# A change to a kernel

A Trainium2 kernel in raw Bass. Each change is traced through the code before it is run; then its result is given, and at the end why.

## The inputs

From the reference program:

~~~python
D_MODEL = 1024
BATCH = 1
SEQ = 512
DEPTH = 1
HG_HEADS = 4
HG_KDIM = 128
HG_VDIM = 128
HG_KWIDTH = HG_HEADS * HG_KDIM
HG_WIDTH = HG_HEADS * HG_VDIM
DA_HEADS = 4
DA_HEAD_DIM = 64
DA_WIDTH = DA_HEADS * 2 * DA_HEAD_DIM
MIX_WIDTH = HG_WIDTH + DA_WIDTH
IN_SIZES = (HG_KWIDTH, HG_KWIDTH, HG_WIDTH, HG_WIDTH, DA_WIDTH, DA_WIDTH, DA_WIDTH)
IN_WIDTH = sum(IN_SIZES)
D_FF = -(-8 * D_MODEL // (3 * 256)) * 256
CHUNK = 64
Q_BLOCK = 128
EPS = 1e-6
N_MOD = 6
HEAD_DIM = 64
NSA_HEADS = 8
NSA_KV_GROUPS = 2
NSA_REP = NSA_HEADS // NSA_KV_GROUPS
SB_HEADS = 8
CMP_BLOCK = 32
CMP_STRIDE = 16
CMP_HIDDEN = 2 * HEAD_DIM
SEL_BLOCK = 64
SEL_TOPK = 8
WINDOW = 512
SEL_Q_CHUNK = 64
D_FF_2 = -(-8 * D_MODEL // (3 * 256)) * 256
RMS_EPS = 1e-6
NEG_INF = -1e30
FORCE_PRIORITY = 1e4
ATTN_SCALE = 1.0 / math.sqrt(HEAD_DIM)
NSA_Q_DIM = NSA_HEADS * HEAD_DIM
NSA_KV_DIM = 6 * NSA_KV_GROUPS * HEAD_DIM
NSA_GATE_DIM = 3 * NSA_HEADS
SB_QKV_DIM = 3 * SB_HEADS * HEAD_DIM
def setup_inputs(seed=0):
    out = dict(first_inputs(seed))
    for name, value in second_inputs(seed + 1).items():
        if name != "x":
            out[name + "_2"] = value
    return out
def setup_inputs(seed=0):
    import zlib
    import numpy as np
    out = dict(_drawn_inputs(seed))
    spreads = {}
    factors = {'b_ada': 4.121,
     'norm1_w': 7.383,
     'hgrn_gnorm_w': 8.0,
     'diff_lambda_q1': 4.001,
     'diff_lambda_k1': 64.0,
     'diff_lambda_q2': 64.0,
     'diff_subln_w': 64.0,
     'norm2_w': 8.0,
     'cmp_pos_k_2': 200.0,
     'cmp_pos_v_2': 23.843,
     'diff_lambda_k2': 8.0}
    for name, (base, spread) in spreads.items():
        noise = np.random.default_rng([zlib.crc32(name.encode()), seed]).standard_normal(out[name].shape)
        drawn = base * np.exp(spread * noise) if base else spread * noise
        out[name] = __import__('jax').numpy.asarray(drawn.astype(out[name].dtype))
    for name, factor in factors.items():
        out[name] = (out[name] * factor).astype(out[name].dtype)
    return out
~~~

## The kernel

This version passes the check below. Parts that the changes do not touch are left out, as marked.

~~~python
from contextlib import ExitStack
import concourse.bass as bass
from concourse import mybir
F32 = mybir.dt.float32
F32R = mybir.dt.float32r
I32 = mybir.dt.int32
ALU = mybir.AluOpType
ACT = mybir.ActivationFunctionType
AX_X = mybir.AxisListType.X
ds = bass.ds
P = 128
T = 512
# ... lines 13 to 34 left out
U1, H1, Y1 = 1, 1, 1
# ... lines 36 to 38 left out
def plan():
    order = [
        Phase("in1", 4, 2, 2, 0), Phase("a1", 7, 2, 2, 0), Phase("da1", 1, 6, 6, 0),
# ... lines 42 to 48 left out
        ph.u0, ph.a0, ph.d0 = u, a, d
        u, a, d = u + ph.iters * ph.units, a + ph.iters * ph.act, d + ph.iters * ph.dve
    return {ph.name: ph for ph in order}, u
def build(nc, t_in, out):
    PH, UNITS = plan()
    ctx = ExitStack()
    with ctx:
# ... lines 56 to 69 left out
        wraw = at("wraw", [P, 2, KT * P])
        wh = at("wh", [P, 2, KT * P], F32R)
        wl = at("wl", [P, 2, KT * P], F32R)
# ... lines 73 to 201 left out
        w_in = [sem("w_in0"), sem("w_in1")]
        w_hi, w_split = sem("w_hi"), sem("w_split")
        unit_done = sem("unit_done")
# ... lines 205 to 242 left out
        W = {n: wview(n) for n in ("w_in", "w_out", "w_ffn_gate", "w_ffn_up", "w_ffn_down", "w_in_2",
# ... lines 244 to 247 left out
        def unit_source(name, i, c, snap):
            def ds(first, n):
                return bass.ds(first if isinstance(first, int) else snap(first), n)
            if name in TILES:
                tile = TILES[name][i * PH[name].units + c]
                return W["w_in"][:, :, tile * P:(tile + 1) * P], KT, P
# ... lines 254 to 294 left out
        RIDE = {"in1": [(i, i + 1, 0, 8) for i in range(4)],
                "a1": [(i, i + 1, 0, 12) for i in range(6)] + [(6, 7, None, 0)],
                "ff1": [(0, 2, 0, 22), (2, 22, 1, -2)], "down1": [(0, 4, 1, 20)]}
        MOD0 = {"in1": 8, "a1": 12, "ff1": 22, "down1": 44}
        TILES = {"in1": [4, 0, 5, 6, 7, 8, 1, 9], "a1": [2, 10, 3, 11, 16, 20, 12, 13, 14, 15, 24, 17, 21, 25],
# ... lines 300 to 304 left out
        A1_UNITS, SLOTS = len(TILES["a1"]), 8 * HEADS1
# ... lines 306 to 309 left out
        SPLIT_AT = {slot_of(KT * n - 1) + 1 if n else 0: n for n in range(A1_UNITS)}
# ... lines 311 to 341 left out
        def _(sp):
            def load_unit(ph, i, c):
# ... lines 344 to 346 left out
                dst = wraw[:, slot, 0:nk * P].rearrange("p (k f) -> p k f", k=nk)[:, :, 0:n]
                if not (isinstance(u, int) and u < 2):
                    sp.wait_ge(w_split, u - 1)
                sp.dma_start(dst, src).then_inc(w_in[slot], 16)
# ... lines 351 to 403 left out
            gemm("a1")
# ... lines 405 to 548 left out
        def _(pe):
            def passes(bank, slot, nk, rh, rl, k0, first, last, tiles=None):
                for k in range(nk):
                    if tiles is not None:
                        pe.wait_ge(tiles[0], tiles[1] + k + 1)
                    a = wh[:, slot, k * P:(k + 1) * P]
                    b = wl[:, slot, k * P:(k + 1) * P]
# ... lines 556 to 558 left out
                mm.then_inc(unit_done, 1)
            def passes_both(banks, slots, rh, rl, n_before, before_tile=None):
                for k in range(KT):
# ... lines 562 to 564 left out
                    for bank, slot in zip(banks, slots):
                        a = wh[:, slot, k * P:(k + 1) * P]
                        b = wl[:, slot, k * P:(k + 1) * P]
# ... lines 568 to 570 left out
                        if k == KT - 1:
                            mm.then_inc(unit_done, 1)
            def take(ph, i, c):
                pe.wait_ge(w_split, i * ph.units + (ph.u0 + c + 1))
# ... lines 575 to 693 left out
            nc.tensor.transpose(B[6][:, 0:P], v1[:], ident[:]).then_inc(unit_done, U1)
# ... lines 695 to 711 left out
            def a1_slot(p):
                ph = PH["a1"]
                for n, k in (divmod(x, KT) for x in range(SLOT_END[p - 1] if p else 0, SLOT_END[p])):
# ... lines 715 to 718 left out
                    a = wh[:, slot, k * P:(k + 1) * P]
                    nc.tensor.matmul(bank[:], a, uh[:, k, :], start=(k == 0), stop=False)
                    nc.tensor.matmul(bank[:], a, ul[:, k, :], start=False, stop=False)
                    mm = nc.tensor.matmul(bank[:], wl[:, slot, k * P:(k + 1) * P], uh[:, k, :], start=False,
                                          stop=(k == KT - 1))
                    if k == KT - 1:
                        mm.then_inc(unit_done, 1)
# ... lines 726 to 832 left out
            def fill1(m, second):
# ... lines 834 to 846 left out
                for k, p in (divmod(x, 3) for x in (range(cut, m1) if second else range(m0, cut))):
                    mm = nc.tensor.matmul(B[1][:], (wl if p == 2 else wh)[:, slot, k * P:(k + 1) * P],
                                          (rl if p == 1 else rh)[:, k, :], start=(k == 0 and p == 0),
                                          stop=(3 * k + p == end - 1))
                if second and m1 == end:
                    mm.then_inc(unit_done, 1)
# ... lines 853 to 961 left out
            def fill(m, second):
# ... lines 963 to 971 left out
                for k, p in (divmod(x, 3) for x in (range(cut, m1) if second else range(m0, cut))):
                    mm = nc.tensor.matmul(B[1][:], (wl if p == 2 else wh)[:, slot, k * P:(k + 1) * P],
                                          (ul if p == 1 else uh)[:, k, :], start=(k == 0 and p == 0),
                                          stop=(k == KT - 1 and p == 2))
                if second and m1 == 3 * KT:
                    mm.then_inc(unit_done, 1)
# ... lines 978 to 1089 left out
        def _(act):
# ... lines 1091 to 1115 left out
            def drain(name, dst, col0, func, part=None):
                ph = PH[name]
                def body(i, m, chunk):
                    for c in range(2):
                        act.wait_ge(unit_done, i * 2 + (ph.u0 + c + 1) + U1)
                        A(dst[:, ds(i * 2 + (col0 + c), 1), :].rearrange("p a t -> p (a t)"),
                          B[(ph.u0 + c) % 2][:], func).then_inc(drain_a, 1)
                    if m is not None:
                        mod_drain(m, chunk, i + MOD0[name])
                over(act, name, body, part=part)
            def residual_squares(name, k, scale=None):
                ph = PH[name]
                for t in range(KT):
                    act.wait_ge(drain_v, ph.d0 + t + 1)
                    square(k, t, SQ_ROOT if scale is None else scale[:, t:t + 1])
                    if scale is not None:
                        raw_square(t)
                    if name in RIDE and t % 2:
                        mod_drain(1, RIDE[name][0][3] + t // 2, t // 2 + MOD0[name])
            def final_squares(k):
                ph = PH["down2"]
                for t in range(KT):
                    act.wait_ge(drain_v, ph.d0 + t + 1)
                    square(k, t)
                    if t < KT - 1:
                        if t >= 2:
                            act.wait_ge(o_t, t - 1)
                        A(resw[:, t % 2], res[:, t, :], ACT.Copy, scale=vt2[:, NORM_F + t:NORM_F + t + 1]).then_inc(o_n, 1)
                    if t:
                        act.wait_ge(o_t, t)
                        A(outb[:, :, (t - 1) * P:t * P], B[2 + (t - 1) % 2][:].rearrange("p (j f) -> p j f", j=NT),
                          ACT.Copy).then_inc(o_c, 1)
            def ffn(name, base):
                ph = PH[name]
                def body(i, m, chunk):
                    act.wait_ge(unit_done, i * 2 + (ph.u0 + 1) + U1)
                    A(sg[:, 0], B[0][:], ACT.Silu).then_inc(drain_a, 1)
                    act.wait_ge(h_ok, i + (base + H1 + 1))
                    A(hh[:, ds(i, 1), :].rearrange("p a t -> p (a t)"), hf[:, 0], ACT.Copy).then_inc(hh_ok, 1)
                    if m is not None:
                        mod_drain(m, chunk, i + MOD0[name])
                over(act, name, body)
            act.wait_ge(ct_in, 32)
            A(sc_c[:], ct[:], ACT.Silu).then_inc(setup_a, 1)
            nc.scalar.preload_act_table(ACT.Sqrt)
            act.wait_ge(const_ok, 5)
            for j in range(NT):
                act.wait_ge(x_in[j], 16)
                if j:
                    act.wait_ge(x_ms, j)
                A(tn[:, 0:2], xin[:, j, :].rearrange("p (a f) -> p a f", a=2), ACT.Square, scale=SQ_ROOT,
                  accum_out=xms[:, j:j + 1]).then_inc(x_ms, 1)
            act.wait_ge(x_ms, NT)
            A(std, xms, ACT.Sqrt, bias=epst).then_inc(x_std, 1)
            act.wait_ge(n_col, 1)
            for j in range(NT):
                A(xn[:, j, :], xin[:, j, :], ACT.Copy, scale=rcol[:, j:j + 1]).then_inc(x_norm, 1)
            for k in range(KT):
                act.wait_ge(y_turned, k + 1)
                A(yt[:, k, :], B[k % 4][:], ACT.Copy).then_inc(y_kept, 1)
            act.wait_ge(vecT, 1)
            A(vt1[:], B[6][:, 0:P], ACT.Copy)
            A(vt2[:], B[6][:, P:2 * P], ACT.Copy).then_inc(vecT_out, 1)
            act.wait_ge(y_kept, KT)
            for g_, (a, b) in enumerate(PAIRS):
                act.wait_ge(gain0_ok, g_ + 1)
                for t in range(a, b):
                    if t >= 4:
                        act.wait_ge(n_ul, t - 3)
                    A(tn[:, t % 4], yt[:, t, :], ACT.Identity, bias=mod1[:, t:t + 1], scale=gain[:, 0, t:t + 1])
                    A(uh[:, t, :], yt[:, t, :], ACT.Identity, bias=mod1[:, t:t + 1],
                      scale=gain[:, 0, t:t + 1]).then_inc(n_uh, 1)
            def a1_drain(n):
                ph = PH["a1"]
                act.wait_ge(unit_done, ph.u0 + n + 1 + U1)
                A(p1[:, TILES["a1"][n], :], B[(ph.u0 + n) % 2][:], ACT.Copy).then_inc(drain_a, 1)
            def log_decay(h):
                act.wait_ge(g_k, h + 1)
                A(ff[:], ff[:], ACT.Ln).then_inc(g_ln, 1)
            def exp_level(h, lv):
                act.wait_ge(g_x, 9 * h + lv + 1)
                if lv < 7:
                    m = LEVELS[lv]
                    xv = xx[:, lv % 2].rearrange("p (n c) -> p n c", c=2 * m)
                    A(xv[:, :, m:2 * m], xv[:, :, m:2 * m], ACT.Exp)
                    A(xv[:, :, 0:m], xv[:, :, 0:m], ACT.Exp, scale=-1.0).then_inc(g_e, 1)
# ... lines 1202 to 1208 stand in the diff
                    mod_drain(0, MOD_AT[p], MOD_AT[p], B[3])
            for n, tile in enumerate(TILES["in1"]):
                act.wait_ge(unit_done, PH["in1"].u0 + n + 1 + U1)
                A(p1[:, tile, :], B[(PH["in1"].u0 + n) % 2][:],
                  ACT.Sigmoid if 4 <= tile < 8 else ACT.Copy).then_inc(drain_a, 1)
                if n % 2 and n < 8:
                    mod_drain(0, 8 + n // 2, 8 + n // 2)
                if n == 1:
                    act.wait_ge(setup_v, 5)
                    A(lsc[:, 4:12], lsc[:, 4:12], ACT.Exp)
                    A(lsc[:, 20:22], lsc[:, 20:22], ACT.Exp).then_inc(setup_a, 1)
                if n == 5:
                    log_decay(0)
                if n == 6:
                    exp_level(0, 0)
            for h in range(HEADS1):
                act.wait_ge(g_turn, 2 * h + 1)
                A(vtm[:], B[3][:], ACT.Copy).then_inc(g_turned, 1)
                for lv in range(1, 8):
                    exp_level(h, lv)
                    drains_of_slot(8 * h + lv - 1)
                drains_of_slot(8 * h + 7)
                exp_level(h, 8)
                if h + 1 < HEADS1:
                    log_decay(h + 1)
                act.wait_ge(g_turn, 2 * h + 2)
                A(kht[:], B[3][:], ACT.Copy).then_inc(g_turned, 1)
                if h + 1 < HEADS1:
                    exp_level(h + 1, 0)
                else:
                    a1_drain(A1_UNITS - 1)
                    for n in range(HEADS1):
                        A(p1[:, 12 + n, :], p1[:, 12 + n, :], ACT.Silu).then_inc(silu_ok, 1)
                act.wait_ge(g_o, h + 1)
                A(p1[:, 8 + h, :], B[2][:], ACT.Copy)
                for c in range(NT):
                    if h or c:
                        act.wait_ge(ss_ok, 4 * h + c)
                    mm = A(junk[:, 0:P], B[2][:, c * P:(c + 1) * P], ACT.Square,
                           scale=SQ_SCALE, accum_out=ssh[:, 4 * h + c:4 * h + c + 1])
                    mm.then_inc(ss_ok, 1)
            nc.scalar.preload_act_table(ACT.Sqrt)
            act.wait_ge(rs_ok, 2)
            A(rsh[:, 0:16], ssh[:, 0:16], ACT.Sqrt, bias=epst, scale=SQ_BACK / P).then_inc(rs_ok, 1)
            def da_exps(m):
                i = m % NT
                act.wait_ge(m_ok, m + 1)
                for ab in range(2):
                    c = 2 * i + ab
                    z = z1[2 * (m % 3) + ab][:, 0:ZLEN[i]]
                    A(z, z, ACT.Exp, bias=nmx[:, c:c + 1], scale=SCALE,
                      accum_out=sums[:, c:c + 1]).then_inc(e_ok, 1)
            def da_taken(m):
                i = m % NT
                act.wait_ge(t_ok, m + 1)
                if m >= 2:
                    act.wait_ge(pv_ok, m - 1)
                A(wt1[m % 2][:, 0:ZLEN[i]], B[2 + m % 2][:, 0:ZLEN[i]], ACT.Copy).then_inc(wt_ok, 1)
            def output_squares(h):
                act.wait_ge(o_clamped, h + 1)
                for c in range(NT):
                    act.wait_ge(ss_ok, 16 + 4 * h + c)
                    A(junk1[:, 0:P], clamped[:, c * P:(c + 1) * P], ACT.Square, scale=SQ_SCALE,
                      accum_out=ssh[:, 16 + 4 * h + c:17 + 4 * h + c]).then_inc(ss_ok, 1)
            for m in range(DA_TILES_N + 3):
                if m - 1 in HG_AT:
                    h = HG_AT[m - 1]
                    act.wait_ge(mx_f, h + 1)
                    A(mixh[:, h, :], p1[:, 12 + h, :], ACT.Copy).then_inc(mx_h, 1)
                if m >= 6 and m % NT == 2:
                    h = m // NT - 1
                    act.wait_ge(pv_ok, 4 * h + 4)
                    A(p1[:, 24 + h, :], B[0][:], ACT.Copy).then_inc(o_kept, 1)
                if m in V_AT:
                    h = V_AT[m]
                    act.wait_ge(v_turn, h + 1)
                    A(vd1[:, h % 2], spare(m)[:], ACT.Copy).then_inc(v_turned, 1)
                if m in SUM_AT:
                    mod_drain(0, SUM_AT[m], SUM_AT[m], spare(m))
                if m < DA_TILES_N:
                    da_exps(m)
                if 2 <= m < DA_TILES_N + 2:
                    da_taken(m - 2)
                if m >= 7 and m % NT == 3:
                    output_squares(m // NT - 1)
                if m < 12 and m % 2:
                    n = m // 2
                    act.wait_ge(unit_done, PH["da1"].u0 + n + 1 + U1)
                    A(p1[:, TILES["da1"][n], :], B[1][:], ACT.Copy).then_inc(drain_a, 1)
            nc.scalar.preload_act_table(ACT.Sqrt)
            output_squares(HEADS1 - 1)
            act.wait_ge(rs_ok, 5)
            A(rsh[:, 16:32], ssh[:, 16:32], ACT.Sqrt, bias=epst, scale=SQ_BACK / P).then_inc(rs_ok, 1)
            for h in range(HEADS1):
                act.wait_ge(mx_f, HEADS1 + h + 1)
                A(mixh[:, HEADS1 + h, :], p1[:, 16 + h, :], ACT.Copy).then_inc(mx_h, 1)
            nc.scalar.preload_act_table(ACT.Sqrt)
            residual_squares("out1", 1)
            norm_std(1)
            act.wait_ge(wf_ok, 2)
            A(wfs[:], wfs[:], ACT.Sqrt).then_inc(wf_ok, 1)
            norm_u(1, mod1[:, 24:32])
# ... lines 1311 to 1317 left out
            for c in range(2):
                bank = B[(ph.u0 + c) % 2]
                act.wait_ge(unit_done, ph.u0 + c + 1 + U1)
                for g_ in range(GROUPS):
                    A(kds[0:64, c, g_, :], bank[64 * g_:64 * g_ + 64, :], ACT.Copy)
                    mm = A(kds[64:128, c, g_, 0:T - 1], bank[64 * g_:64 * g_ + 64, 1:T], ACT.Copy)
# ... lines 1324 to 1326 left out
            drain("qa2", qa, 0, ACT.Copy, part=(0, 1))
# ... lines 1328 to 1332 left out
            for r in range(REP):
                mm = A(hcr[:, :, r, :], hc[:, 1], ACT.Copy)
            mm.then_inc(c_hg, 1)
            drain("qa2", qa, 0, ACT.Copy, part=(1, 2))
            act.wait_ge(c_kv, 1)
            A(kc[:], B[2][:, 0:GROUPS * CPAD].rearrange("p (g n) -> p g n", g=GROUPS), ACT.Copy).then_inc(c_kvc, 1)
            A(vc[:], B[3][:, 0:P].rearrange("p (g d) -> p g d", g=GROUPS), ACT.Copy).then_inc(c_kvc, 1)
            def kv_drain(c):
                ph = PH["kv2"]
                bank, part = B[(ph.u0 + c) % 2], KV_PARTS[c]
                act.wait_ge(unit_done, ph.u0 + c + 1 + U1)
                if part in (2, 4):
                    for g_ in range(GROUPS):
                        for half in range(2):
                            mm = A(kdup[64 * half:64 * half + 64, part // 2 - 1, g_, :],
                                   bank[64 * g_:64 * g_ + 64, :], ACT.Copy)
                elif part in (3, 5):
                    mm = A(vswT[:, part // 2 - 1, :], bank[:], ACT.Copy)
# ... lines 1351 to 1353 left out
            def take_tile(n):
                act.wait_ge(v2_turn, n + 1)
                bank = B[2 + n % 2]
                if n == 0:
                    mm = A(gt[:], bank[:].rearrange("p (i c) -> p i c", i=NT)[:, :, 0:24], ACT.Copy)
                else:
                    mm = A(vsw[:, n - 1] if n < 3 else vbt[:, n - 3], bank[:], ACT.Copy)
# ... lines 1361 to 1372 left out
            def fill_drain(m):
# ... lines 1374 to 1377 left out
                act.wait_ge(unit_done, ph.u0 + n + 1 + U1)
                if ph.name == "b2":
                    A(qkvb[:, n, :], B[1][:], ACT.Copy).then_inc(drain_a, 1)
                else:
                    A(gs[:, n // 2 + 4 * (n % 2), :], B[1][:], ACT.Sigmoid).then_inc(drain_a, 1)
            def take_pair(m):
                act.wait_ge(a_pv, m + 1)
                A(mih[:, closes(m), :], B[0][:], ACT.Copy).then_inc(mh_ok, 1)
            def pair_taken(m):
# ... lines 1387 to 1389 left out
                for ab in range(2):
                    act.wait_ge(a_t, 2 * m + ab + 1)
                    A(wt2[2 * (m % 2) + ab][:, 0:ZLEN[i]], B[2 + ab][:, 0:ZLEN[i]], ACT.Copy).then_inc(a_wt, 1)
# ... lines 1393 to 1410 left out
            for m in range(ATT_TILES + 3):
# ... lines 1412 to 1422 left out
                if m == 0:
                    act.wait_ge(c_t, 1)
                    A(wct[:, 0], B[2][:], ACT.Copy)
                    A(wct[:, 1], B[3][:], ACT.Copy).then_inc(c_wt, 1)
                fill_drain(m)
            act.wait_ge(ml_ok, 8)
            for i in range(KT):
                if i >= 4:
                    ph = PH["mergeB"]
                    for c in range(2):
                        act.wait_ge(unit_done, ph.u0 + 4 * (i - 4) + c + 1 + U1)
# ... lines 1434 to 1436 left out
                A(yh[:, i, :], yf[:, 0], ACT.Copy).then_inc(y_h, 1)
# ... lines 1438 to 1448 left out
            for j in (1, 3):
                A(outb[:, j, 0:D - P], outb[:, j, 0:D - P], ACT.Copy, scale=rcol[:, j:j + 1]).then_inc(o_row[j], 1)
                A(outb[:, j, D - P:D], B[5 + j % 2][:, j * P:(j + 1) * P], ACT.Copy, scale=rcol[:, j:j + 1]).then_inc(o_row[j], 1)
        @block.vector
        def _(v):
            V = nc.vector
            seq = [0]
            def split(u, slot, landed=None, nk=KT):
                first = isinstance(u, int) and u < 2
                v.wait_ge(w_in[slot], 16 * (u // 2 + 1) if landed is None else landed)
                if not first:
                    v.wait_ge(unit_done, u - 1 + U1)
                n = nk * P
                V.tensor_copy(wh[:, slot, 0:n], wraw[:, slot, 0:n]).then_inc(w_hi, 1)
                v.wait_ge(w_hi, u + 1)
                V.tensor_tensor(wl[:, slot, 0:n], wraw[:, slot, 0:n], wh[:, slot, 0:n].bitcast(F32),
                                ALU.subtract).then_inc(w_split, 1)
            def ahead(ph, i, c, nk=KT):
                uc = ph.u0 + c + 1
                landed = None if isinstance(i, int) else i * (8 * ph.units) + 16 * (uc // 2 + 1)
                split(i * ph.units + uc, uc % 2, landed, nk)
# ... lines 1470 to 1496 left out
            def first_lo(t):
                v.wait_ge(n_uh, t + 1)
                V.tensor_tensor(ul[:, t, :], tn[:, t % 4], uh[:, t, :].bitcast(F32), ALU.subtract).then_inc(n_ul, 1)
# ... lines 1500 to 1513 left out
            def add_residual(name, gates, skip_last=False):
                ph = PH[name]
                per = ph.units // 2
                def body(i, last=False):
                    for t in range(2):
# ... lines 1519 to 1521 left out
                        v.wait_ge(unit_done, i * ph.units + (ph.u0 + (t + 1) * per) + U1)
# ... lines 1523 to 1537 left out
            def norm_u(nu, shift):
                v.wait_ge(gain_ok, nu)
                v.wait_ge(n_rstd, nu)
                for t in range(KT + 1):
# ... lines 1542 to 1544 left out
                        V.scalar_tensor_tensor(tn[:, t % 4], res[:, t, :], gain[:, nu, t:t + 1], B[7][:],
                                               op0=ALU.mult, op1=ALU.mult).then_inc(n_t, 1)
                    if t:
                        s = t - 1
                        v.wait_ge(n_uh, KT * nu + s + 1)
                        V.scalar_tensor_tensor(ul[:, s, :], tn[:, s % 4], shift[:, s:s + 1],
                                               uh[:, s, :].bitcast(F32), op0=ALU.add,
                                               op1=ALU.subtract).then_inc(n_ul, 1)
            def gains(nu, modt, vt, norm_row, sc_col):
                V.scalar_tensor_tensor(gain[:, nu, :], modt[:, sc_col:sc_col + 8], 1.0,
                                       vt[:, norm_row:norm_row + 8], op0=ALU.add, op1=ALU.mult).then_inc(gain_ok, 1)
            def ffn(name, base):
                ph = PH[name]
                def body(i, begun=False):
                    if not begun:
                        ahead(ph, i, 0)
                    ahead(ph, i, 1)
                    v.wait_ge(unit_done, i * 2 + (ph.u0 + 2) + U1)
                    v.wait_ge(drain_a, i + (ph.a0 + 1))
                    V.tensor_tensor(hf[:, 0], sg[:, 0], B[1][:], ALU.mult).then_inc(h_ok, 1)
                    v.wait_ge(hh_ok, i + (base + 1))
                    V.tensor_tensor(hl[:, ds(i, 1), :].rearrange("p a t -> p (a t)"), hf[:, 0],
                                    hh[:, ds(i, 1), :].rearrange("p a t -> p (a t)").bitcast(F32),
                                    ALU.subtract).then_inc(hl_ok, 1)
                body(0, begun=True)
                loop(ph, body, (1, ph.iters))
            sv = [0]
            def link(ins):
                ins.then_inc(setup_v, 1)
                sv[0] += 1
                v.wait_ge(setup_v, sv[0])
            V.memset(tiny[:, 45:46], 0.0).then_inc(drain_v, 2)
            V.memset(tiny[:, 46:47], 0.0).then_inc(h_ok, H1)
            V.memset(tiny[:, 47:48], 0.0).then_inc(y_f, Y1)
            v.wait_ge(g_iota, 2)
            mk = [0]
            def mlink(ins):
                ins.then_inc(g_zero, 1)
                mk[0] += 1
                v.wait_ge(g_zero, mk[0])
            S_, T_ = lmask[:, 6, :], lmask[:, 7, :]
            gtm, xor, ge, lt = (scrap[:, n, :] for n in range(4))
            mlink(V.tensor_tensor(gtm, T_, S_, ALU.is_gt))
            mlink(V.tensor_tensor(xor, T_, S_, ALU.bitwise_xor))
            mlink(V.tensor_scalar(lmask[:, 7, :], xor, 0.0, None, ALU.is_equal))
            def level_masks(levels):
                for lv in levels:
                    m = LEVELS[lv]
                    mlink(V.tensor_scalar(ge, xor, float(m), None, ALU.is_ge))
                    mlink(V.tensor_scalar(lt, xor, float(2 * m), None, ALU.is_lt))
                    mlink(V.tensor_tensor(ge, ge, lt, ALU.mult))
                    mlink(V.tensor_tensor(lmask[:, lv, :], ge, gtm, ALU.mult))
            level_masks(range(7))
            v.wait_ge(x_std, 1)
            V.reciprocal(rcol, std).then_inc(n_col, 1)
            for k in range(KT):
                v.wait_ge(x_turned, k + 1)
                V.tensor_copy(res[:, k, :], B[k % 4][:]).then_inc(x_kept, 1)
            v.wait_ge(setup_a, 1)
            mod_products(0, 0, KT)
            split(0, 0)
            split(1, 1)
            v.wait_ge(vecT_out, 1)
            first_mods(0)
            first_mods(1)
            mod_products(1, 0, 4)
            first_lo(0)
            mod_products(1, 4, 6)
            first_lo(1)
            mod_products(1, 6, KT)
            first_lo(2)
            first_lo(3)
            mod_products(2, 0, 2)
            first_mods(2)
            mod_products(2, 2, 6)
            first_lo(4)
            mod_products(2, 6, KT)
            first_lo(5)
            first_mods(3)
            first_lo(6)
# ... lines 1625 to 1631 stand in the diff
                V.tensor_scalar(ff[:], fk, oml[:, h:h + 1], lbs[:, h:h + 1], ALU.mult, ALU.add).then_inc(g_f, 1)
                v.wait_ge(g_f, h + 1)
                V.tensor_scalar(fk, ff[:], -1.0, 1.0, ALU.mult, ALU.add).then_inc(g_k, 1)
            def decay_sums(h):
                v.wait_ge(g_ln, h + 1)
                V.tensor_tensor_scan(bb[:], rmask[:], ff[:], 0.0, ALU.mult, ALU.add).then_inc(g_bb, 1)
                v.wait_ge(g_bb, h + 1)
            def exponents(lv):
                m = LEVELS[lv]
                bv = bb[:].rearrange("p (n c) -> p n c", c=2 * m)
                xv = xx[:, lv % 2].rearrange("p (n c) -> p n c", c=2 * m)
                ref = bv[:, :, m - 1:m].broadcast_to([P, T // (2 * m), 2 * m])
                V.tensor_tensor(xv, bv, ref, ALU.subtract).then_inc(g_x, 1)
            split(2, 0)
            split(3, 1)
            l0, l1 = vt1[:, LB:LB + 4], vt1[:, LB + 4:LB + 8]
            link(V.tensor_tensor(lsc[:, 0:4], l0, l1, ALU.max))
            link(V.tensor_tensor(lsc[:, 4:8], l0, lsc[:, 0:4], ALU.subtract))
            link(V.tensor_tensor(lsc[:, 8:12], l1, lsc[:, 0:4], ALU.subtract))
            v.wait_ge(lam_in, 16 * 4)
            for m in range(2):
                link(V.tensor_tensor_reduce(lamv[:, 2 * m, :], lamv[:, 2 * m, :], lamv[:, 2 * m + 1, :], 1.0, 0.0,
                                            ALU.mult, ALU.add, lsc[:, 20 + m:21 + m]))
            split(4, 0)
            v.wait_ge(setup_a, 2)
            link(V.tensor_tensor(lsc[:, 12:16], lsc[:, 4:8], lsc[:, 8:12], ALU.add))
            link(V.reciprocal(lsc[:, 16:20], lsc[:, 12:16]))
            link(V.tensor_tensor(lbs, lsc[:, 4:8], lsc[:, 16:20], ALU.mult))
            link(V.tensor_scalar(oml, lbs, -1.0, 1.0, ALU.mult, ALU.add))
            link(V.tensor_tensor(lsc[:, 22:23], lsc[:, 20:21], lsc[:, 21:22], ALU.subtract))
            link(V.tensor_scalar(nlam, lsc[:, 22:23], LAMBDA_INIT, -1.0, ALU.add, ALU.mult))
            split(5, 1)
            split(6, 0)
            forget(0)
            split(7, 1)
            v.wait_ge(const_ok, 5 + 2)
            decay_sums(0)
            exponents(0)
            split(8, 0)
            for h in range(HEADS1):
                q, fk = p1[:, h, :], p1[:, 4 + h, :]
                def products(lv):
                    m = LEVELS[lv]
                    n = 7 * h + lv
                    if lv == 0:
                        v.wait_ge(drain_a, DRAINED[h])
                    v.wait_ge(g_e, 9 * h + lv + 1)
                    if n >= 2:
                        v.wait_ge(g_p, 8 * h + lv - 1 if lv >= 2 else 8 * (h - 1) + 8)
                    if h and lv < 2:
                        v.wait_ge(g_turn, 2 * h)
                    ev = xx[:, lv % 2].rearrange("p (n c) -> p n c", c=2 * m)
                    for dst, src, a in ((ql, q, m), (kl, fk, 0)):
                        dv = dst[:, lv % 2].rearrange("p (n c) -> p n c", c=2 * m)
                        sv_ = src.rearrange("p (n c) -> p n c", c=2 * m)
                        V.tensor_tensor(dv[:, :, a:a + m], sv_[:, :, a:a + m], ev[:, :, a:a + m],
                                        ALU.mult).then_inc(g_qk, 1)
                def merge(lv):
                    n = 8 * h + lv
                    v.wait_ge(g_p, n + 1)
                    if n:
                        v.wait_ge(g_a, n)
                    if h and lv == 0:
                        v.wait_ge(g_o, h)
                    V.copy_predicated(am[:].rearrange("p (c t) -> p c t", c=NT),
                                      lmask[:, lv, :].unsqueeze(1).broadcast_to([P, NT, P]),
                                      B[4 + n % 4][:].rearrange("p (c t) -> p c t", c=NT)).then_inc(g_a, 1)
                if h == 0:
                    v.wait_ge(g_cleared, 3)
                for lv in range(7):
                    if lv + 1 < 7:
                        if lv:
                            v.wait_ge(g_qk, 2 * (7 * h + lv))
                        elif h:
                            v.wait_ge(g_s, 3 * h)
                        exponents(lv + 1)
                    products(lv)
                    if lv:
                        merge(lv - 1)
                    if 8 * h + lv in SPLIT_AT:
                        split_next(SPLIT_AT[8 * h + lv])
# ... lines 1713 to 1715 left out
                V.tensor_tensor(xx[:, 0].rearrange("p (c t) -> p c t", c=NT),
                                bb[:].rearrange("p (c t) -> p c t", c=NT)[:, :, P - 1:P].broadcast_to([P, NT, P]),
                                bb[:].rearrange("p (c t) -> p c t", c=NT), ALU.subtract).then_inc(g_x, 2)
# ... lines 1719 to 1727 left out
                if 8 * h + 7 in SPLIT_AT:
                    split_next(SPLIT_AT[8 * h + 7])
# ... lines 1730 to 1801 left out
            def mix_rest(h):
                v.wait_ge(mx_h, h + 1)
                V.tensor_tensor(mixl[:, h, :], p1[:, 12 + h, :], mixh[:, h, :].bitcast(F32),
                                ALU.subtract).then_inc(mx_l, 1)
            def add_out1(ph, t, bank):
                v.wait_ge(unit_done, ph.u0 + t + 1 + U1)
                V.scalar_tensor_tensor(res[:, t, :], bank[:], mod1[:, 16 + t:17 + t], res[:, t, :],
                                       op0=ALU.mult, op1=ALU.add).then_inc(drain_v, 1)
            def split_out1(name, t):
                u = PH[name].u0 + t
                split(u, u % 2, None, NT)
# ... lines 1813 to 1815 left out
            for m in range(DA_TILES_N + 3):
# ... lines 1817 to 1840 left out
                if m < DA_TILES_N + 2 and m % 2 == 0:
                    if m < 10:
                        u = PH["da1"].u0 + m // 2 + 1
                        split(u, u % 2)
# ... lines 1845 to 1869 left out
            for t in range(KT):
                if t + 1 < KT:
                    split_out1("out1", t + 1)
                else:
                    split(PH["ff1"].u0, PH["ff1"].u0 % 2)
                add_out1(PH["out1"], t, OUT1_BANKS[t])
            split(PH["ff1"].u0 + 1, (PH["ff1"].u0 + 1) % 2)
# ... lines 1877 to 1880 left out
            split(PH["kc2"].u0 + 1, (PH["kc2"].u0 + 1) % 2)
# ... lines 1882 to 1926 left out
            V.tensor_tensor(z3, z3, cmx.unsqueeze(2).broadcast_to([P, 32, CPAD]), ALU.subtract).then_inc(c_v, 1)
# ... lines 1928 to 1944 left out
            def rest_of_pair(pair):
                v.wait_ge(mh_ok, pair + 1)
                V.tensor_tensor(mil[:, pair, :], B[0][:], mih[:, pair, :].bitcast(F32),
                                ALU.subtract).then_inc(ml_ok, 1)
            def fill_split(m):
# ... lines 1950 to 1952 left out
                split(u, u % 2, None, 4 if u >= PH["mergeA"].u0 else KT)
# ... lines 1954 to 2020 left out
            def unit_after(ph, i, c):
# ... lines 2022 to 2024 left out
                split(u, u % 2, None, 4 if short else KT)
            def y_rest(i):
                v.wait_ge(y_h, i + 1)
                V.tensor_tensor(yl[:, i, :], yf[:, 0], yh[:, i, :].bitcast(F32), ALU.subtract).then_inc(y_l, 1)
            unit_after(PH["mergeA"], 0, 0)
            rest_of_pair(7)
            for i in range(KT):
# ... lines 2032 to 2037 left out
                for b in range(2):
                    if ph.name == "mergeB":
                        v.wait_ge(drain_a, ph.a0 + 2 * j + b + 1)
                    v.wait_ge(unit_done, ph.u0 + ph.units * j + ph.units - 2 + b + 1 + U1)
# ... lines 2042 to 2050 left out
            split(PH["ff2"].u0 + 1, (PH["ff2"].u0 + 1) % 2)
# ... lines 2052 to 2069 left out
_INS = [
    "x", "c", "w_ada", "b_ada", "norm1_w", "w_in", "hgrn_lb_logits", "hgrn_gnorm_w", "diff_lambda_q1",
# ... lines 2072 to 2091 left out
~~~

## The check

Each version is built for the chip and then run in the instruction-level simulator with its race detector on. The run must end, and the outputs must be finite and agree with the reference within bounds. A version can fail by a data race, a semaphore race, a deadlock, NaN or inf, wrong values, a read of memory that it has not written, or a refusal by the build. The simulator fills memory that was never written with NaN and refuses most reads of bytes that still belong to an earlier tile.

## Change 1, to the kernel above

~~~diff
--- before.py
+++ after.py
@@ -1202,7 +1202,16 @@
                 else:
                     src, dst = (bb[:], xx[:, 1]) if lv == 7 else (xx[:, 0], xx[:, 0])
                     A(dst, src, ACT.Exp).then_inc(g_e, 1)
+            def cast_next(n):
+                u = PH["a1"].u0 + n + 1
+                slot = u % 2
+                act.wait_ge(w_hi, u)
+                act.wait_ge(w_in[slot], 16 * (u // 2 + 1))
+                act.wait_ge(unit_done, u - 1 + U1)
+                A(wh[:, slot, :], wraw[:, slot, :], ACT.Copy).then_inc(w_hi, 1)
             def drains_of_slot(p):
+                if p in SPLIT_AT:
+                    cast_next(SPLIT_AT[p])
                 if p in DRAIN_AT:
                     a1_drain(DRAIN_AT[p])
                 if p in MOD_AT:
@@ -1625,7 +1634,10 @@
             first_lo(7)
             def split_next(n):
                 u = PH["a1"].u0 + n + 1
-                split(u, u % 2)
+                slot = u % 2
+                v.wait_ge(w_hi, u + 1)
+                V.tensor_tensor(wl[:, slot, :], wraw[:, slot, :], wh[:, slot, :].bitcast(F32),
+                                ALU.subtract).then_inc(w_split, 1)
             def forget(h):
                 fk = p1[:, 4 + h, :]
                 v.wait_ge(drain_a, DRAINED[4 + h])
~~~

### Trace

1. The diff, hunk by hunk.
 - Hunk 1 (scalar engine) adds `cast_next(n)`. It waits `w_hi` >= u, `w_in[slot]` and `unit_done`, then writes `wh[:, slot, :]` from `wraw` and increments `w_hi`. `drains_of_slot(p)` calls it first when `p in SPLIT_AT`.
 - Hunk 2 (vector engine) changes `split_next(n)`. It now waits `w_hi` >= u+1 and writes `wl` from `wraw` and `wh`, incrementing `w_split`. Its own cast and its `w_in` and `unit_done` waits are gone.

2. Operands. `A(wh[:, slot, :], wraw[:, slot, :], ACT.Copy)` reads SBUF F32 and writes SBUF F32R, 128 partitions by KT*P = 1024 elements. The Trainium skill allows ScalarE to read and write SBUF, and `uh`, read as the matching hi part, is also written by an activation. With KT = 8, `n = nk*P` in `split` is also the whole slot, so the extents match.

3. Are the removed waits still covered? Before: `w_in[slot]` at 16*(u//2+1), `unit_done` at u-1+U1, `w_hi` at u+1. Now the scalar engine takes the first two before its cast, and the vector engine waits for the cast. First trip: n = 0, `PH["in1"]` has 4*2 = 8 units from u0 = 0, so a1.u0 = 8, u = 9, slot 1. `w_in[1]` >= 16*5 = 80 is the fifth load into slot 1. `unit_done` >= 8+1 = 9 means units 0 to 7 plus the one preset. Unit 7 was the last PE reader of slot 1. The write of `wl` follows through `w_hi`. This closes for data hazards on `wh`, `wl` and `wraw`.

4. Can `w_hi` be met by another increment? Vector `split(8, 0)` brings it to 9. The cast of u = 9 waits for 9, then makes 10; vector waits for 10. The next cast waits for 10, already made by the same engine. After a1, `split(u)` on the vector engine increments only after the vector engine has waited for the previous cast. The increments are in one chain, so no semaphore race appears.

5. Now the order on the two queues. Vector, head h, trip lv:
 `exponents(lv + 1)` if lv+1 < 7, `products(lv)`, `merge(lv - 1)`, then `if 8 * h + lv in SPLIT_AT: split_next(...)`.
 Scalar: `for lv in range(1, 8): exp_level(h, lv); drains_of_slot(8 * h + lv - 1)`, then `drains_of_slot(8 * h + 7)`, then `exp_level(h, 8)`.
 So the cast for slot 8h+lv stands behind `exp_level(h, lv + 1)`.

6. First trip, slot 0: the scalar engine is in `exp_level(0, 1)`, which waits `g_x` >= 2. Vector issues `exponents(0)` before the loop and `exponents(1)` in trip 0, ahead of `split_next`. `g_x` reaches 2, and the cast of u = 9 goes through. No cycle there.

7. Middle trip, lv = 3 in head 1: scalar needs `g_x` >= 9+4+1 = 14 for `exp_level(1, 4)`. Vector has given 9 for head 0, then `exponents(0)` to `exponents(4)` = 5 more by trip 3. That makes 14 before `split_next`. The cycle closes harmlessly for lv = 0 to 5, since `exponents(lv + 1)` precedes the split in the same trip.

8. Last loop trip, lv = 6. Guard `if lv + 1 < 7` is false, so trip 6 posts no `g_x`. Head h has posted `exponents(0..6)`, seven in all: `g_x` = 9h+7. The cast for slot 8h+6 stands behind `exp_level(h, 7)`, whose first line is `act.wait_ge(g_x, 9 * h + lv + 1)` = 9h+8. The missing increments come from `V.tensor_tensor(xx[:, 0]..., ALU.subtract).then_inc(g_x, 2)`, which stands after the loop, past `split_next` of trip 6. Seven plus two is nine, the stride of the waits, so the omitted lines leave no spare increment.

9. So with 8h+6 in `SPLIT_AT`: vector waits in `split_next` for `w_hi` >= u+1; the scalar cast that gives it sits behind a wait for `g_x` >= 9h+8; that increment stands later on the vector queue. Both queues are in program order, and the Trainium skill describes these queues as strict FIFO. Neither moves. Before the change `split` made its own cast there and did not depend on that scalar position.

10. Is a slot congruent to 6 modulo 8 a key? `SPLIT_AT = {slot_of(KT * n - 1) + 1 if n else 0: n for n in range(A1_UNITS)}` has 14 units over `SLOTS` = 32; `slot_of` and `SLOT_END` are left out. With an even spread, 112 tiles over 32 slots is 3.5 per slot. For n = 6, tile 47 falls in slot 13 (tiles 45.5 to 49), key 14 = 8*1+6. For n = 13, tile 103 falls in slot 29 (101.5 to 105), key 30 = 8*3+6. Four positions, 6, 14, 22 and 30, would all have to be missed to escape, with about 14 keys in 32 slots. The table itself is not printed, so this is strongly likely rather than proved.

11. Slot 8h+7 is a second place. The scalar cast there stands before `exp_level(h, 8)`, while vector `split_next(SPLIT_AT[8 * h + 7])` follows omitted lines. If those wait for `g_e` of level 8, the cast still precedes it on the scalar queue and does not depend on vector reaching its split, so that order alone does not block: vector proceeds once level 8 is done. The cast's waits are on the DMA, PE and an earlier `w_hi`. This place stays unfaulted by printed lines.

12. Does the cast's `unit_done` wait block? At key p it needs unit u-2 = a1.u0+n-1, whose last tile lies in slot p-1 by the definition of the key. The PE order of `a1_slot` calls is left out, but the same count was met by vector before. No fault is shown here.

13. Weighing. Operands, extents, `w_hi` counting and buffer reuse hold. The fault is the circular wait at the lv = 6 slot: `split_next` waits on a cast queued behind `exp_level(h, 7)`, which needs the post-loop `g_x`. It is certain whenever a key is 6 modulo 8, and an even spread gives 14 and 30. The forecast is a deadlock, with the remaining doubt in the omitted slot table.

Verdict before the run: it deadlocks (chance of passing: 12 in 100).

### Result

The version deadlocked.

~~~text
DeadlockException: Deadlock detected!
simulate(): machine quiescent with 12 timeline(s) still parked — deadlock:
  Core 0: ACT waits for DVE, DVE waits for ACT.
  The program has branches, so an instruction said to be still to come may never run.
  Core 0: ACT is stuck at I-6938 (Activation, kernel.py:1204): g_x (Sem171) is 16 and must be >= 17. DVE I-8700 (TensorTensor, kernel.py:1728) would add 2, but comes 4 instructions after I-8694, where DVE is stuck; 16 more instructions would add to it.
  Core 0: DVE is stuck at I-8694 (TensorTensor, kernel.py:1639): w_hi (Sem132) is 15 and must be >= 16. ACT I-6942 (Activation, kernel.py:1211) would add 1, but comes 2 instructions after I-6938, where ACT is stuck; 111 more instructions would add to it.
  Core 0: PE is stuck at I-2008 (EventSemaphore, just before kernel.py:755): g_kh (Sem177) is 1 and must be >= 2. DVE I-8709 (TensorTensor, kernel.
~~~

## Trying a fix

Steps 8 to 10 found this fault. ACT's `g_x` at 16 against 17 is `9 * h + lv + 1` with h = 1, lv = 7; DVE's `w_hi` at 15 against 16 is u = 15, n = 6, so the key is 14. The PE line is cut.

~~~diff
--- before.py
+++ after.py
@@ -1211,5 +1211,5 @@
                 A(wh[:, slot, :], wraw[:, slot, :], ACT.Copy).then_inc(w_hi, 1)
             def drains_of_slot(p):
-                if p in SPLIT_AT:
+                if p in SPLIT_AT and p % 8 != 6:
                     cast_next(SPLIT_AT[p])
                 if p in DRAIN_AT:
@@ -1235,4 +1235,6 @@
                 A(vtm[:], B[3][:], ACT.Copy).then_inc(g_turned, 1)
                 for lv in range(1, 8):
+                    if lv == 7 and 8 * h + 6 in SPLIT_AT:
+                        cast_next(SPLIT_AT[8 * h + 6])
                     exp_level(h, lv)
                     drains_of_slot(8 * h + lv - 1)
~~~

The cast for slot 8h+6 now precedes `exp_level(h, 7)`, so DVE can leave `split_next` and post the last `g_x`. Its `unit_done` wait concerns a unit ending by slot 8h+5. Each cast still runs once and in unit order, so the `w_hi` chain holds. The likely key 30 is mended too. Remaining risks are the left-out PE order and an ordering or rounding fault that the deadlock hid; both look small. Chance of passing: 86 in 100.

The patched version passed the check.

The run confirms that no circular wait is left and that the outputs agree; the patched version was not run on a chip. It cures the fault: the Copy stays on ACT, and only its place for slots 8h+6 changes. At a key there, `exp_level(h, 7)` now stands behind the cast and its waits on `w_hi`, `w_in` and `unit_done`. The try's statement that the unit behind the `unit_done` wait ends by slot 8h+5 rests on `SLOT_END`, which is left out; the run shows only that the cast's waits do not block. Neither hunk was tested alone.

## Why change 1 failed

An engine that takes its instructions in order must not put a producer behind a wait whose increment the consumer issues only after taking that product. The rule comes from the code's waits, with the Trainium skill's PSUM page stating that ScalarE and VectorE queues are strict FIFO. Before the change DVE made the cast itself in `split`, so ACT's place did not matter. A chip would hang at the same waits (not run).

The trace in hindsight. The forecast was right, and steps 8 and 9 decided it. Step 10 rested on left-out lines (`slot_of`, `SLOT_END`) and assumed an even spread; the failing run settles that doubt for key 14, as estimated. Key 30 was not reached in that run. Step 11 also leaned on omitted lines; the patched version keeps the slot 8h+7 order and passes, so a cast there, if keyed, does not block in the simulator.

To carry over. When half of a two-step operation moves to another in-order engine, check at each call site, the last loop trip included, that the new producer does not queue behind a wait whose increment the consumer issues only after its own wait for the product.
